# A change to a kernel

A Trainium2 kernel in raw Bass. Each change is traced through the code before it is run; then its result is given, and at the end why.

## The inputs

From the reference program:

~~~python
D_MODEL = 1024
BATCH = 1
SEQ = 2048
DEPTH = 1
HEAD_DIM = 64
MIX_WIDTH = D_MODEL
FOX_HEADS = (MIX_WIDTH // 2) // HEAD_DIM
SWA_Q_HEADS = (MIX_WIDTH // 2) // HEAD_DIM
SWA_KV_HEADS = 2
SWA_GROUP = SWA_Q_HEADS // SWA_KV_HEADS
WINDOW = 128
Q_BLOCK = 128
ROPE_THETA = 10000.0
RMS_EPS = 1e-6
FOX_W = FOX_HEADS * HEAD_DIM
SWA_W = SWA_Q_HEADS * HEAD_DIM
SWA_KV_W = SWA_KV_HEADS * HEAD_DIM
IN_SIZES = (FOX_W, FOX_W, FOX_W, FOX_HEADS, FOX_W, SWA_W, SWA_KV_W, SWA_KV_W, SWA_W)
IN_WIDTH = FOX_W * 4 + FOX_HEADS + SWA_W * 2 + SWA_KV_W * 2
N_META = 16
MIX_WIDTH_2 = D_MODEL
ATTN_WIDTH = MIX_WIDTH_2 // 2
HGRN_WIDTH = MIX_WIDTH_2 - ATTN_WIDTH
ATTN_HEADS = 8
ATTN_HEAD_DIM = ATTN_WIDTH // ATTN_HEADS
KV_RANK = 128
IDX_HEADS = 4
IDX_DIM = 64
TOPK_MAX = 256
HGRN_EXPAND = 128
HGRN_HEADS = HGRN_WIDTH // HGRN_EXPAND
HGRN_CHUNK = 64
REL_BUCKETS = 32
REL_MAX_DIST = 128
DN_ALPHA = (2 * DEPTH) ** 0.25
DN_BETA = (8 * DEPTH) ** -0.25
EPS = 1e-6
def setup_inputs(seed=0):
    out = dict(first_inputs(seed))
    for name, value in second_inputs(seed + 1).items():
        if name != "x":
            out[name + "_2"] = value
    return out
def setup_inputs(seed=0):
    import zlib
    import numpy as np
    out = dict(_drawn_inputs(seed))
    spreads = {}
    factors = {'sinks': 8.0,
     'meta_tokens_2': 6.66,
     'rel_bias_2': 8.0,
     'kv_norm_g_2': 8.0,
     'hgrn_norm_g_2': 2.851,
     'ln_b_2': 2.676}
    for name, (base, spread) in spreads.items():
        noise = np.random.default_rng([zlib.crc32(name.encode()), seed]).standard_normal(out[name].shape)
        drawn = base * np.exp(spread * noise) if base else spread * noise
        out[name] = __import__('jax').numpy.asarray(drawn.astype(out[name].dtype))
    for name, factor in factors.items():
        out[name] = (out[name] * factor).astype(out[name].dtype)
    return out
~~~

## The kernel

This version passes the check below. Parts that the changes do not touch are left out, as marked.

~~~python
import numpy as np
from contextlib import ExitStack
import concourse.bass as bass
from concourse import mybir
F32 = mybir.dt.float32
F32R = mybir.dt.float32r
BF16 = mybir.dt.bfloat16
I32 = mybir.dt.int32
ALU = mybir.AluOpType
ACT = mybir.ActivationFunctionType
AX = mybir.AxisListType
ds = bass.ds
P = 128
S = 2048
# ... lines 15 to 21 left out
class Tally:
    def __init__(self, eng, sem):
        self.eng, self.sem, self.at, self.lap, self.base = eng, sem, 0, 0, 0
    def up(self, ins):
        ins.then_inc(self.sem, 1)
        self.at += 1
        return ins
    def settle(self):
        self.eng.wait_ge(self.sem, self.lap + self.at)
    def enter(self, i, per):
        self.base, self.per, self.lap = self.at, per, i * per
# ... lines 33 to 43 left out
    def sem(self, name):
        self.used.append(self.nc.alloc_semaphore(name=name))
        return self.used[-1]
# ... lines 47 to 52 left out
def stage_modulate(nc, used, x, c, c_act, w_ada, b_ada, g_pre, hT, positions, inv_freq, turns, first_weights):
# ... lines 54 to 60 left out
    with ExitStack() as own:
# ... lines 62 to 66 left out
        ident, ones = m.sb("identA", [P, P]), m.sb("onesA", [P, 1])
# ... lines 68 to 88 left out
        s_const = m.sem("a_constants_made")
# ... lines 90 to 126 left out
        def _(gp):
# ... lines 128 to 131 left out
            gp.affine_select(out=ident[:], in_=ident[:], compare_op=ALU.not_equal, fill=1.0, base=0,
                             pattern=[[-1, P]], channel_multiplier=1).then_inc(s_const, 1)
# ... lines 134 to 183 left out
        def _(v):
# ... lines 185 to 226 left out
            v.sem_inc(s_ang, 1)
            add_weights(4)
            add_weights(5)
            v.wait_ge(s_const, 1)
# ... lines 231 to 271 left out
        def _(pe):
            pe.wait_ge(s_vec, 48)
            pe.wait_ge(s_const, 1)
            pe.matmul(pvec[:, 0:4 * DC], lhsT=vectors[:], rhs=ident[0:4 * DC, 0:4 * DC], start=True, stop=True).then_inc(s_flat, 1)
# ... lines 276 to 300 left out
        self.before = before
# ... lines 302 to 311 left out
def stage_project(nc, used, tag, hT, w, jobs, forget=None, first_weights=None, gate=None, ahead=None, stored=None):
# ... lines 313 to 316 left out
    with ExitStack() as own:
# ... lines 318 to 322 left out
        if any(j.pieces is not None for j in jobs):
# ... lines 324 to 328 left out
        if forget is not None:
            f_src, b_fgate, cum2 = forget
            tri, ones, ident = (m.sb(tag + x, [P, P]) for x in ("tri", "ones", "ident"))
# ... lines 332 to 445 left out
        def _(gp):
            def split(job, n, pl):
# ... lines 448 to 457 left out
                gp.sem_inc(s_tick, 1)
# ... lines 459 to 462 left out
            def constants():
# ... lines 464 to 471 left out
                own_.up(gp.affine_select(out=ident[:], in_=ident[:], compare_op=ALU.not_equal, fill=1.0, base=0,
                                         pattern=[[-1, P]], channel_multiplier=1))
                own_.up(gp.affine_select(out=tri[:], in_=ones[:], compare_op=ALU.is_ge, fill=0.0, base=0,
                                         pattern=[[1, P]], channel_multiplier=-1))
                own_.settle()
                gp.sem_inc(s_tri, 1)
            sweep(gp, split, ((1, constants),))
        @block.tensor
        def _(pe):
# ... lines 481 to 501 left out
            def turn_cum():
                pe.wait_ge(s_cum, 1)
                pe.transpose(pC[:, 2], f_hi[:].bitcast(F32), ident[:])
                pe.transpose(pC[:, 3], f_lo[:], ident[:]).then_inc(s_turn, 1)
# ... lines 506 to 557 left out
        def _(v):
# ... lines 559 to 581 left out
            def run_forget():
# ... lines 583 to 597 left out
                v.sem_inc(s_cum, 1)
# ... lines 599 to 627 left out
HD = 64
H = 8
def make_masks(gp, own_, ident, mask_diag=None, mask_prev=None):
    own_.up(gp.memset(ident, 0.0))
    own_.settle()
    own_.up(gp.affine_select(out=ident, in_=ident, compare_op=ALU.not_equal, fill=1.0, base=0,
                             pattern=[[-1, P]], channel_multiplier=1))
    for mk, op_base in ((mask_diag, 0), (mask_prev, 1)):
# ... lines 636 to 639 left out
        if op_base == 0:
            own_.up(gp.affine_select(out=mk, in_=mk, compare_op=ALU.is_ge, fill=NEG, base=0,
                                     pattern=[[-1, P]], channel_multiplier=1))
        else:
            own_.up(gp.affine_select(out=mk, in_=mk, compare_op=ALU.is_gt, fill=NEG, base=0,
                                     pattern=[[1, P]], channel_multiplier=-1))
# ... lines 646 to 667 left out
    n_ = lambda s: tag + s
# ... lines 669 to 821 left out
        own_ = Tally(v, s_dve)
# ... lines 823 to 882 left out
def stage_turn(nc, used, rows, meta, blocks, hT_meta, HT, stored, ahead):
    NB = 4
    with ExitStack() as own:
        m = Memory(nc, own, used)
        ident = m.sb("identT", [P, P])
# ... lines 888 to 894 left out
        s_m, s_const, s_gp = m.sem("t_meta_loaded"), m.sem("t_identity"), m.sem("t_pool_own")
# ... lines 896 to 912 left out
        def _(gp):
# ... lines 914 to 916 left out
            gp.affine_select(out=ident[:], in_=ident[:], compare_op=ALU.not_equal, fill=1.0, base=0,
                             pattern=[[-1, P]], channel_multiplier=1).then_inc(s_const, 1)
        @block.tensor
        def _(pe):
            pe.wait_ge(s_const, 1)
# ... lines 922 to 982 left out
def stage_recur(nc, used, QH, FH, FHm, IV, IVm, first, norm_g, RR, lift, room, next_queries):
# ... lines 984 to 1009 left out
    for step, h in seq:
        if step in range(NL + 1) or step == "norm":
            order[step, h] = grid
            grid += 1
        elif step in ("values", "turn", "update", "out"):
# ... lines 1015 to 1049 left out
    with ExitStack() as own:
# ... lines 1051 to 1068 left out
        ident = m.sb("identG", [P, P])
# ... lines 1070 to 1086 left out
        s_ident, s_zero, s_const, s_gp, s_dve = (m.sem("g_" + n) for n in ("identity", "products_blank", "constants", "pool_own", "dve_own"))
# ... lines 1088 to 1116 left out
        def _(sp):
# ... lines 1118 to 1149 left out
            def store_lifted(k, what, n):
# ... lines 1151 to 1153 left out
                elif what in ("high", "low"):
# ... lines 1155 to 1158 left out
                elif what == "values":
# ... lines 1160 to 1162 left out
            for step, h in seq:
# ... lines 1164 to 1169 left out
                if (step, h) == ("turn", GH - 1):
                    sp.wait_ge(s_mv, GH)
                    for half in (slice(0, HD), slice(HD, P)):
# ... lines 1173 to 1186 left out
        def _(gp):
            own_ = Tally(gp, s_gp)
            own_.up(gp.memset(ident[:], 0.0))
# ... lines 1190 to 1192 left out
            own_.up(gp.affine_select(out=ident[:], in_=ident[:], compare_op=ALU.not_equal, fill=1.0, base=0,
                                     pattern=[[-1, P]], channel_multiplier=1))
            own_.settle()
            own_.up(gp.tensor_copy(sel[:, 0, :], ident[:]))
            own_.settle()
            gp.sem_inc(s_ident, 1)
            own_.up(gp.memset(ones[:], 1.0))
            own_.up(gp.tensor_scalar(minus[:], ident[:], -1.0, None, ALU.mult))
            own_.settle()
            gp.sem_inc(s_zero, 1)
            for l in range(1, 5):
# ... lines 1204 to 1208 left out
                own_.up(gp.affine_select(out=view, in_=view, compare_op=ALU.is_ge, fill=0.0, base=0,
                                         pattern=[[-2 * w, nb], [0, 2 * w]], channel_multiplier=1))
                own_.settle()
                own_.up(gp.affine_select(out=view, in_=view, compare_op=ALU.is_gt, fill=0.0, base=w,
                                         pattern=[[2 * w, nb], [0, 2 * w]], channel_multiplier=-1))
# ... lines 1214 to 1216 left out
                gp.sem_inc(s_const, 1)
# ... lines 1218 to 1232 left out
        def _(act):
# ... lines 1234 to 1240 left out
            def take_lifted(k, what, n):
# ... lines 1242 to 1246 left out
                elif what == "turn_uk":
                    act.activation(uk[:].rearrange("p j d -> p (j d)"), pL[:], ACT.Copy).then_inc(s_lx, 1)
                    act.wait_ge(s_const, 4)
# ... lines 1250 to 1252 left out
                elif what == "squares":
# ... lines 1254 to 1261 left out
                elif what == "values":
# ... lines 1263 to 1279 left out
            for step, h in seq:
# ... lines 1281 to 1291 left out
                elif step == "prepare":
# ... lines 1293 to 1296 left out
                elif step == "values":
# ... lines 1298 to 1303 left out
                elif step == "turn":
# ... lines 1305 to 1310 left out
                elif step == "out":
# ... lines 1312 to 1323 left out
                elif step == "norm":
# ... lines 1325 to 1334 left out
                elif step in range(1, NL + 1) and WIDE[step - 1] > MERGED:
# ... lines 1336 to 1345 left out
                elif step not in ("prepare", "keys", "queries"):
# ... lines 1347 to 1349 left out
        def _(v):
# ... lines 1351 to 1361 left out
            def level(l, h):
                b, u = h % 2, order[l, h]
                w = WIDE[l - 1]
                if l == 0 or w <= MERGED:
                    if l == 0 and h < 2:
                        v.wait_ge(s_zero, 1)
                    if l and h == 0:
                        v.wait_ge(s_const, l)
                    for g in range(NG):
                        v.wait_ge(s_lv[g], u + 1)
                        to = AT[b][:, columns(g)].rearrange("p (c t) -> p c t", t=P)
                        if l == 0:
                            last = v.tensor_tensor(to, pG[:, g], ident[:].unsqueeze(1).to_broadcast([P, 4, P]), ALU.mult)
# ... lines 1375 to 1388 left out
            for at, (step, h) in enumerate(seq):
# ... lines 1390 to 1400 left out
                elif (step, h) == ("prepare", 0):
# ... lines 1402 to 1412 left out
                elif step == "prepare":
# ... lines 1414 to 1417 left out
                elif step == "keys" and h:
# ... lines 1419 to 1422 left out
                elif step == "queries":
# ... lines 1424 to 1429 left out
                elif step == "update":
# ... lines 1431 to 1449 left out
                elif step == "norm":
# ... lines 1451 to 1458 left out
        def _(pe):
            def beside(step, h, spot):
# ... lines 1461 to 1467 left out
                elif what == "turn_uk":
                    for j in range(4):
                        last = pe.transpose(pL[:, j * P:(j + 1) * P], uk[:, j, :], ident[:])
                elif what == "squares":
# ... lines 1472 to 1474 left out
                elif what == "high":
# ... lines 1476 to 1478 left out
                elif what == "low":
# ... lines 1480 to 1500 left out
            for step, h in seq:
                b = h % 2
                if step in range(NL + 1):
# ... lines 1504 to 1507 left out
                    elif step == 0:
                        pass
                    elif step == 1:
# ... lines 1511 to 1526 left out
                elif step == "values":
                    pe.wait_ge(s_vl, 32 * rank("values", h) + 32)
                    products(step, h, lambda k, t, c: pe.transpose(pX[:, k, c, :], VT[:, tile(t)], ident[:]))
# ... lines 1530 to 1532 left out
                    pe.transpose(pM[0:NMETA, P:2 * P], VT[:, S:E], ident[:]).then_inc(s_mv, 1)
                elif step == "turn":
                    pe.wait_ge(s_kup, level_rank(NL, h) + 1)
                    products(step, h, lambda k, t, c: pe.transpose(pX[:, k, c, :], KS[b][:, tile(t)], ident[:]))
                    pe.wait_ge(s_mkc, rank(step, h))
                    pe.wait_ge(s_mvc, 2 * (h // 2) + 2)
                    pe.transpose(pM[0:NMETA, 0:P], KS[b][:, S:E], ident[:]).then_inc(s_mk, 1)
                elif step == "update":
# ... lines 1541 to 1548 left out
                elif step == "out":
# ... lines 1550 to 1560 left out
                elif step == "norm":
# ... lines 1562 to 1571 left out
QB4 = 512
NJ = S // QB4
class Head:
    def __init__(self, z, g, v, q=None, k=None, raw=None, cum=None, sink=None):
        self.z, self.g, self.v, self.q, self.k = z, g, v, q, k
        self.raw, self.cum, self.sink = raw, cum, sink
        self.local = raw is not None
class Sweep:
    def __init__(self, heads, meta):
        self.heads, self.meta = heads, meta
        self.units, self.chunks, self.blocks = [], [], []
        self.unit0, self.chunk0, self.chunk_of = [], [], []
        self.head_unit0, self.head_chunk0, self.head_block0 = [], [], []
        for h in range(len(heads)):
# ... lines 1586 to 1588 left out
            for j in range(NJ):
                self.unit0.append(len(self.units))
                self.chunk0.append(len(self.chunks))
# ... lines 1592 to 1599 left out
        self.chunk0.append(len(self.chunks))
        self.head_unit0.append(len(self.units))
        self.lead = max(len(self.tiles(h, NJ - 1)) for h in range(len(heads))) + 5
# ... lines 1603 to 1613 left out
        for B, unit in enumerate(self.unit0[:-1]):
            last = done[self.chunk0[B + 1] - 1]
# ... lines 1616 to 1620 left out
    def parts(self, h, i):
        return 1 if self.heads[h].local else -(-self.seen(i) // QB4)
    def tiles(self, h, j):
        if self.heads[h].local:
            return range(max(0, 4 * j - 1), 4 * j + 4)
        return range(-(-self.seen(4 * j + 3) // P))
    def columns(self, h, j, kt):
        if self.heads[h].local:
            return max(0, kt - 4 * j) * P, min(QB4, (kt - 4 * j + 2) * P)
        return max(0, kt * P - self.meta - j * QB4), QB4
# ... lines 1631 to 1634 left out
def mask_tile_col(j, kt):
    return max(0, kt * P - NMETA - j * QB4) // P * P
MASK_TILES = [(j, kt) for j in range(NJ) for kt in range(4 * j + 5)]
MASK_WIDTHS = [QB4 - mask_tile_col(j, kt) for j, kt in MASK_TILES]
# ... lines 1639 to 1643 left out
def stage_attend(nc, used, tag, heads, NB, lent, ahead, late=(), rel=None, turns=None, sinks=None, follow=None):
    meta = 0 if rel is None else NMETA
    sw = Sweep(heads, meta)
    NH, NK, U, NBL = len(heads), meta + S, len(sw.units), len(sw.blocks)
    NKT = -(-NK // P)
    PVLAG, TAIL, SR, PR = (2, 10, 3, 3) if rel is None else (3, 11, 3, 4)
    HALF, GATES, OUTS = QB4 // 2, 4, 4 if rel is None else 2
    local_no = {h: n for n, h in enumerate(h for h in range(NH) if heads[h].local)}
    plain_no = {h: sum(1 for g in range(h) if g % NB == h % NB and not heads[g].local)
                for h in range(NH) if not heads[h].local}
    sink_no = {B: n for n, B in enumerate(B for B in range(NBL) if heads[sw.blocks[B][0]].local)}
    sink_block = {n: B for B, n in sink_no.items()}
    with ExitStack() as own:
        m = Memory(nc, own, used)
        n_ = lambda s: tag + s
        ident = m.sb(n_("ident"), [P, P])
        identb = m.sb(n_("identb"), [P, P], BF16)
        ident_r = m.sb(n_("identr"), [P, P], F32R)
        QA, QL = ([m.sb(n_(f"{x}{b}"), [P, S], F32R) for b in range(NB)] for x in ("QA", "QL"))
        KA, KL = ([m.sb(n_(f"{x}{b}"), [P, NK], F32R) for b in range(NB)] for x in ("KA", "KL"))
        vv = m.sb(n_("vv"), [P, NB, NKT, P])
        PT = m.sb(n_("PT"), [P, PR, QB4])
        mxc = m.sb(n_("mxc"), [P, 2, 4, NJ + 1])
        Mx = m.sb(n_("Mx"), [P, 4 if rel is None else 1, P], F32R)
        Mx_columns = Mx[:, :, 96] if rel is None else Mx[:, 0].rearrange("p (r c) -> p r c", r=4)[:, :, 0]
        zz = m.sb(n_("zz"), [P, GATES, QB4])
        w, oz = (m.sb(n_(x), [P, 2, HALF]) for x in ("w", "oz"))
        G = m.sb(n_("G"), [P, OUTS, HALF])
        if rel is None:
            maskf = m.sb(n_("maskf"), [P, 2, 2, P])
            mask = m.sb(n_("mask"), [P, 2, 2, P], BF16)
            last_mask = m.sb(n_("lastmask"), [P, QB4], BF16)
            junk = maskf[:].rearrange("p z a b -> p (z a b)").bitcast(BF16).rearrange("p (z k) -> p z k", z=2)
        else:
# ... lines 1678 to 1680 left out
            junk = m.sb(n_("junk"), [P, 2, QB4], BF16)
            biasf = m.sb(n_("biasf"), [P, 2, 2, BAND])
            bias = m.sb(n_("bias"), [P, 2, 3, BAND], F32R)
        if local_no:
            cosT, sinT, rqs, rks = (lent[:, 2 * z:2 * z + 2].rearrange("p a b -> p (a b)") for z in range(4))
            rq, rk = (m.sb(n_(x), [P, S]) for x in ("rq", "rk"))
            snk, snk8 = m.sb(n_("snk"), [P, H]), m.sb(n_("snk8"), [P, H])
            es = m.sb(n_("es"), [P, 2, QB4])
            only = m.sb(n_("only"), [P, P])
        pM = m.ps(n_("pM"), [P, 2, QB4])
        pS = m.ps(n_("pS"), [P, SR, QB4])
# ... lines 1692 to 1697 stand in the diff
        s_hi = [m.sem(n_(f"high_parts_loaded{b}")) for b in range(NB)]
        s_lo = [m.sem(n_(f"low_parts_loaded{b}")) for b in range(NB)]
        s_cum = [m.sem(n_(f"cum_loaded{b}")) for b in range(NB)]
        s_v = [m.sem(n_(f"values_loaded{b}")) for b in range(NB)]
        s_z = [m.sem(n_(f"gates_loaded{b}")) for b in range(GATES)]
# ... lines 1703 to 1716 left out
        if local_no:
            s_tab, s_rk = m.sem(n_("turn_tables_loaded")), m.sem(n_("raw_keys_loaded"))
            s_snk = m.sem(n_("sinks_loaded"))
            s_es = m.sem(n_("sink_exponentials"))
        lower, upper = slice(0, HD), slice(HD, P)
# ... lines 1722 to 1731 left out
        def chunk_keys(h, j, r, c):
            i = 4 * j + r
            if heads[h].local:
                return max(0, i - 1) * P, (i + 1) * P
            return c * QB4, min((c + 1) * QB4, sw.seen(i))
        def near(i, c, wd):
            first = i * P - BACK
            a, b = max(first, c * QB4, 0), min(first + BAND, c * QB4 + wd)
            return (a - c * QB4, a - first, b - a) if b > a else None
        def near_turned(j, kt):
            first = kt * P - NMETA
            a, b = max(first, j * QB4), min(first + BAND, (j + 1) * QB4)
            return (a - j * QB4, a - first, b - a) if b > a else None
        if follow is not None:
            def pieces(b):
                return [t[b][:, z * D:(z + 1) * D] for t in (QA, QL, KA, KL) for z in range(2)]
# ... lines 1748 to 1752 left out
            programs = follow(m, OutPlace(
                pieces(gone), pieces(going), parts[0:2], parts[2:4], rq[:].rearrange("p (b k t) -> p b k t", b=2, k=DC),
                rk[:].rearrange("p (b d) -> p b d", b=2), zz[:].rearrange("p (b a) k -> p b (a k)", b=2),
                es[:].rearrange("p a b -> p (a b)"),
# ... lines 1757 to 1759 left out
        def _(sp):
            def load_head(h):
                b, hd = h % NB, heads[h]
# ... lines 1763 to 1772 left out
                if not hd.local:
                    if rel is None:
                        sp.dma_start(QA[b][lower].bitcast(F32), hd.q[0]).then_inc(s_hi[b], 16)
                    sp.dma_start(KA[b][lower].bitcast(F32), hd.k[0]).then_inc(s_hi[b], 16)
                if hd.cum is not None:
                    if h < NB:
                        sp.wait_ge(s_blank[b], 1)
                    sp.dma_start(KA[b][HD:HD + 2, :].bitcast(F32), hd.cum).then_inc(s_cum[b], 16)
# ... lines 1781 to 1789 left out
            def load_values(h):
# ... lines 1791 to 1793 left out
                if meta:
                    sp.dma_start(vv[0:NMETA, b, NT, 0:HD], heads[h].v[NT * P:E]).then_inc(s_v[b], 16)
                sp.dma_start(vv[:, b, 0:NT, 0:HD], heads[h].v[0:NT * P].rearrange("(t p) d -> p t d", p=P)
# ... lines 1797 to 1802 left out
            def store(B):
                h, j = sw.blocks[B]
                sp.wait_ge(s_norm, B + 1)
                for z, half in enumerate((lower, upper)):
                    at = j * QB4 + z * HALF
                    sp.dma_start(heads[h].g[:, at:at + HALF], G[half, B % OUTS]).then_inc(s_st[B % OUTS], 16)
# ... lines 1809 to 1812 left out
            def load_turned_masks(j):
                tiles = list(sw.tiles(0, j))
                first, last = MASK_AT[j, 0], MASK_AT[j, tiles[-1]]
                nk, end = sw.keys(j, tiles[-1]), last + QB4 - mask_tile_col(j, tiles[-1])
                sp.dma_start(mkt[:, first:last], MKT[:, first:last]).then_inc(s_mt[j], 16)
                sp.dma_start(mkt[0:nk, last:end], MKT[0:nk, last:end]).then_inc(s_mt[j], 16)
            if local_no:
                sp.dma_start(snk[:], sinks.to_broadcast([P, H])).then_inc(s_snk, 16)
# ... lines 1821 to 1832 left out
            for h in range(1, NB):
                load_head(h)
                load_values(h)
                if local_no and h == 1:
# ... lines 1837 to 1840 left out
            for B in range(NBL):
# ... lines 1842 to 1848 left out
                if (h, j) == ((NH - 1, 0) if follow is None else (NH - 3, 2)):
                    sp.wait_ge(s_part, 2 * (NH - 1 if rel is not None else len(local_no)))
# ... lines 1851 to 1860 left out
                return
            for b in range(OUTS):
                sp.wait_ge(s_st[b], 32 * (NBL // OUTS))
        @block.gpsimd
        def _(gp):
            own_ = Tally(gp, s_gp)
# ... lines 1867 to 1891 stand in the diff
            def ones_beside_values(b):
                step(gp.memset(vv[:, b, :, HD:P], 1.0))
                gp.sem_inc(s_ones[b], 1)
            def blank(b):
                step(gp.memset(KA[b][HD:P, :].bitcast(F32), 0.0))
                step(gp.memset(KA[b][96:97, :].bitcast(F32), -1.0))
                gp.sem_inc(s_blank[b], 1)
                step(gp.memset(QA[b][HD:P, :].bitcast(F32), 0.0))
                if heads[0].cum is not None:
                    step(gp.memset(QA[b][HD:HD + 2, :].bitcast(F32), 1.0))
                gp.sem_inc(s_blank[b], 1)
# ... lines 1903 to 1911 left out
            PIECES = [slice(at, at + QB4) for at in range(0, S, QB4)]
# ... lines 1913 to 1920 left out
            def load_raw(h):
                q, k = heads[h].raw
                for dst, src, sem in ((rk, k, s_rk), (rq, q, s_rq)):
                    if src is not None:
                        for z in range(4):
                            row = HD // 2 * (z % 2)
                            gp.dma_start(dst[z * 32:z * 32 + 32, :], src[row:row + 32]).then_inc(sem, 16)
                for dst, src, sem in ((rks, k, s_rk), (rqs, q, s_rq)):
                    if src is not None:
                        for z in range(4):
                            row = HD // 2 * (1 - z % 2)
                            gp.dma_start(dst[z * 32:z * 32 + 32, :], src[row:row + 32]).then_inc(sem, 16)
            def split_local(h):
                n, b = local_no[h], h % NB
                if n == 0:
                    gp.wait_ge(s_tab, 128)
                if heads[h].raw[1] is not None:
# ... lines 1938 to 1943 left out
                else:
                    gp.wait_ge(s_blank[b], 2)
                for at in PIECES:
                    own_.up(gp.tensor_copy(QA[b][lower, at], rq[lower, at]))
                    own_.up(gp.tensor_copy(KA[b][lower, at], rk[lower, at]))
                own_.settle()
                gp.sem_inc(s_part, 1)
# ... lines 1951 to 1956 left out
                for at in PIECES:
                    own_.up(gp.tensor_tensor(QL[b][lower, at], rq[lower, at], QA[b][lower, at].bitcast(F32), ALU.subtract))
# ... lines 1959 to 1962 left out
                gp.sem_inc(s_part, 1)
            def split_queries(h):
# ... lines 1965 to 1968 left out
                for at in PIECES:
                    own_.up(gp.tensor_copy(QA[b][lower, at], rq[lower, at]))
                own_.settle()
                gp.sem_inc(s_part, 1)
                for at in PIECES:
                    own_.up(gp.tensor_copy(QL[b][upper, at], rq[upper, at]))
                for at in PIECES:
                    own_.up(gp.tensor_tensor(QL[b][lower, at], rq[lower, at], QA[b][lower, at].bitcast(F32), ALU.subtract))
                own_.settle()
                gp.sem_inc(s_part, 1)
# ... lines 1979 to 1984 stand in the diff
            if locals_:
                gp.wait_ge(s_lo[0], 64)
                load_raw(locals_[0])
            for h in range(NH if rel is not None else 0):
                split_bias(h)
# ... lines 1990 to 2003 left out
        def _(pe):
            def max_scores(n):
                h, j, r, c = sw.chunks[n]
                b, i, hd = h % NB, 4 * j + r, heads[h]
                k0, k1 = chunk_keys(h, j, r, c)
                wd = k1 - k0
                if n == sw.head_chunk0[h]:
                    if hd.local:
                        pe.wait_ge(s_part, 2 * local_no[h] + 1)
                    elif rel is None:
                        pe.wait_ge(s_hi[b], 32 * plain_no[h] + 32)
                    else:
                        if h >= 1:
                            pe.wait_ge(s_part, 2 * h - 1)
                        pe.wait_ge(s_hi[b], 16 * plain_no[h] + 16)
# ... lines 2019 to 2031 stand in the diff
                last = pe.matmul(bank, lhsT=QA[b][0:96, i * P:(i + 1) * P], rhs=KA[b][0:96, k0:k1],
                                 start=True, stop=True)
                if rel is not None and near(i, c, wd):
                    to, frm, k = near(i, c, wd)
                    last = pe.matmul(pM[:, n % 2, to:to + k], lhsT=ident_r[:], rhs=bias[:, b, 0, frm:frm + k],
                                     start=False, stop=True, skip_group_check=True)
# ... lines 2038 to 2043 stand in the diff
                    last = pe.matmul(pR[:, r], lhsT=Mx[:, r], rhs=ident_r[:], start=True, stop=True)
                last.then_inc(s_tr, 1)
            def scores(u):
                h, j, kt = sw.units[u]
                hd, b, B, k = heads[h], h % NB, h * NJ + j, u % SR
# ... lines 2049 to 2054 stand in the diff
                    if j == 0:
                        if hd.local:
                            pe.wait_ge(s_part, 2 * local_no[h] + 2)
                        elif rel is None:
                            pe.wait_ge(s_lo[b], 64 * plain_no[h] + 64)
                        else:
# ... lines 2061 to 2067 left out
                keys, queries = slice(kt * P, kt * P + nk), slice(j * QB4 + c0, j * QB4 + c1)
                bank = pS[0:nk, k, c0:c1]
                pe.matmul(bank, lhsT=KA[b][:, keys], rhs=QA[b][:, queries], start=True, stop=False)
                last = pe.matmul(bank, lhsT=KL[b][:, keys], rhs=QL[b][:, queries], start=False, stop=True)
                if hd.local:
                    a = P if kt == 4 * j - 1 else 0
                    near_mask = mask[:, 1].rearrange("p a b -> p (a b)")[:, a:a + c1 - c0]
                    last = pe.matmul(bank, lhsT=identb[:], rhs=near_mask, start=False, stop=True, skip_group_check=True)
                elif rel is None and kt >= 4 * j:
                    last = pe.matmul(pS[:, k, c0:c0 + P], lhsT=identb[:], rhs=mask[:, 1, 0], start=False, stop=True,
                                     skip_group_check=True)
                if rel is not None:
                    if near_turned(j, kt):
                        to, frm, wd = near_turned(j, kt)
                        for z in (1, 2):
                            last = pe.matmul(pS[0:nk, k, to:to + wd], lhsT=ident_r[:, 0:nk], rhs=bias[:, b, z, frm:frm + wd],
                                      start=False, stop=True, skip_group_check=True)
                last.then_inc(s_sc, 1)
            def values(u):
# ... lines 2087 to 2095 left out
                        pe.wait_ge(s_v[b], (32 if meta else 16) * (h // NB + 1))
                if heads[h].local and u == sw.unit0[B]:
                    n = sink_no[B]
                    pe.wait_ge(s_es, n + 1)
                    pe.matmul(pO[:, B % 2], lhsT=only[:], rhs=es[:, n % 2], start=True, stop=True)
                pe.wait_ge(s_ex if rel is None else s_masked, u + 1)
# ... lines 2102 to 2108 stand in the diff
                for n in chunks_at(u):
                    max_scores(n)
                if 0 <= u < U:
                    scores(u)
                if 0 <= u - PVLAG < U:
                    values(u - PVLAG)
# ... lines 2115 to 2117 left out
        def _(act):
# ... lines 2119 to 2126 left out
            def max_rows(B):
                h, j = sw.blocks[B]
                act.wait_ge(s_tr, B + 1)
                if rel is None:
                    last = act.activation(QA[h % NB][96:P, j * QB4:(j + 1) * QB4], pR[96:P].rearrange("p a b -> p (a b)"),
                                          ACT.Copy)
                else:
                    for r in range(4):
                        at = j * QB4 + r * P
                        last = act.activation(QA[h % NB][96:97, at:at + P], pR[32 * r:32 * r + 1, 0], ACT.Copy)
                last.then_inc(s_mr, 1)
            def load_gate(B):
# ... lines 2139 to 2142 left out
                for half in (lower, upper):
                    act.dma_start(zz[half, B % GATES], heads[h].z[:, j * QB4:(j + 1) * QB4]).then_inc(s_z[B % GATES], 16)
            def gate(B):
                h, j = sw.blocks[B]
                act.wait_ge(s_z[B % GATES], 32 * (B // GATES) + 32)
                act.activation(zz[upper, B % GATES], zz[upper, B % GATES], ACT.Exp, scale=-1.0).then_inc(s_ez, 1)
            def sink(B):
                h, j = sw.blocks[B]
                if heads[h].local:
# ... lines 2152 to 2157 stand in the diff
            if rel is not None:
                for j in range(NJ):
                    at = slice(j * QB4, (j + 1) * QB4)
                    act.activation(QA[0][lower, at], rq[lower, at], ACT.Copy).then_inc(s_fh, 1)
                for j in range(NJ):
                    at = slice(j * QB4, (j + 1) * QB4)
# ... lines 2164 to 2166 left out
            act.wait_ge(s_const, 1)
# ... lines 2168 to 2184 left out
        def _(v):
            own_ = Tally(v, s_dve)
            def take_max(n):
# ... lines 2188 to 2192 left out
                if rel is not None:
                    at = OFF[i] + i * NMETA + c * QB4
                    seen = chosen[:, at:at + wd]
                elif heads[h].local:
                    seen = mask[:, 0].rearrange("p a b -> p (a b)")[:, 2 * P - wd:2 * P]
                elif c == sw.parts(h, i) - 1:
                    seen = last_mask[:, QB4 - wd:QB4]
# ... lines 2200 to 2213 left out
                p = PT[0:nk, u % PR, c0:c1]
                v.scalar_tensor_tensor(p, p, CAP, mkt[0:nk, at + c0:at + c1], ALU.min, ALU.mult).then_inc(s_masked, 1)
            def max_columns(B):
                h, j = sw.blocks[B]
                v.wait_ge(s_mx, sw.chunk0[B + 1])
# ... lines 2219 to 2225 stand in the diff
                    v.sem_inc(s_stat, 1)
                    return
                runs = [(r, sw.parts(h, 4 * j + r)) for r in range(4)]
                for n in sorted(set(p for _, p in runs)):
                    a, b = min(r for r, p in runs if p == n), max(r for r, p in runs if p == n) + 1
# ... lines 2231 to 2247 left out
            def finish(B):
                v.wait_ge(s_oz, B + 1)
                if B >= OUTS:
                    v.wait_ge(s_st[B % OUTS], 32 * (B // OUTS))
                own_.settle()
# ... lines 2253 to 2276 stand in the diff
                    masked(u - 1)
                for n in chunks_at(u):
                    h, j = sw.chunks[n][0:2]
                    if rel is not None and h == 0 and n == sw.chunk0[j]:
                        v.wait_ge(s_mk[j], 64)
                    take_max(n)
                    if n + 1 in sw.chunk0:
                        max_columns(sw.chunk0.index(n + 1) - 1)
# ... lines 2285 to 2299 left out
def stage_choose(nc, used, blocks, hT_meta, HT, w, strips, QI, KW, MK, MKT, first_weights, next_head):
    CH = 512
    FREE = TOPK // P
    NQ = NT - FREE
# ... lines 2304 to 2312 left out
    for n, (z, s) in enumerate(tiles):
        if n in (NS - 2, NS):
            products += [(n, 2 * z), (n + 1, 2 * z), (n, 2 * z + 1), (n + 1, 2 * z + 1)]
        elif n not in (NS - 1, NS + 1):
# ... lines 2317 to 2345 left out
    def runs(i, kt0):
        j, out = i // 4, []
        for z, kt in enumerate(group(i, kt0)):
            at = MASK_AT[j, kt] + i % 4 * P - mask_tile_col(j, kt)
            if out and keys_of(i, kt) == P and at - out[-1][1] == out[-1][2] * QB4:
# ... lines 2351 to 2357 left out
    with ExitStack() as own:
# ... lines 2359 to 2362 left out
        ident, causal = m.sb("identI", [P, P]), m.sb("causalI", [P, P])
        identb = m.sb("identbI", [P, P], BF16)
# ... lines 2365 to 2367 left out
        found, key, cand, low, mask = (m.sb(n + "I", [P, NQ], I32) for n in ("found", "key", "cand", "low", "msk"))
        ones, bits = m.sb("onesbI", [P, NQ], I32), m.sb("bitsI", [P, BITS], I32)
        T, count, want, bump, quota = (m.sb(n + "I", [P, NQ]) for n in ("T", "count", "want", "bump", "quota"))
# ... lines 2371 to 2383 left out
        s_first = m.sem("c_first_weights_high")
# ... lines 2385 to 2390 left out
        s_in, s_const, s_gp, s_dve, s_act = (m.sem("i_" + n) for n in (
# ... lines 2392 to 2409 left out
        def wait_mask(eng, i):
            if i < FREE:
                eng.wait_ge(s_const, 1)
# ... lines 2413 to 2467 left out
        def _(gp):
            own_ = Tally(gp, s_gp)
            make_masks(gp, own_, ident[:], causal[:])
            for ins in (gp.tensor_copy(identb[:], ident[:]), gp.memset(mk_free[:], 0.0)):
# ... lines 2472 to 2480 left out
            gp.sem_inc(s_const, 1)
# ... lines 2482 to 2516 left out
            gp.sem_inc(s_bits, 1)
# ... lines 2518 to 2525 left out
        def _(pe):
# ... lines 2527 to 2555 left out
            def turn_mask(n):
# ... lines 2557 to 2560 left out
                for kt in group(i, kt0):
                    rows = keys_of(i, kt)
                    last = pe.matmul(pS[0:rows, n % 4 // 2, n % 2, (kt - kt0) * P:(kt - kt0 + 1) * P],
                                     lhsT=mk(i)[:, kt * P:kt * P + rows], rhs=identb[:], start=True, stop=True)
                last.then_inc(s_mt, 1)
            for p in range(NP_):
                product(p)
                if p == LATER:
                    pe.wait_ge(s_const, 1)
                    pe.wait_ge(s_in, 16)
                    for t in range(NT):
                        last = pe.transpose(pS[:, 1, 1, t * IH:(t + 1) * IH], w_T[:, t * P:(t + 1) * P],
                                            ident[0:IH, 0:IH])
# ... lines 2574 to 2583 left out
        def _(act):
# ... lines 2585 to 2608 left out
            def mask_out(n):
# ... lines 2610 to 2627 left out
                for z, at, many, rows in runs(i, kt0):
# ... lines 2629 to 2631 left out
                    to = MKT[:, at:at + (many - 1) * QB4 + P]
                    to = bass.AP(to.tensor, to.offset, [list(to.ap[0]), [QB4, many], [1, P]])
# ... lines 2634 to 2639 left out
            act.activation(w_part[0][0][:], early[:], ACT.Copy).then_inc(s_first, 1)
# ... lines 2641 to 2652 left out
            for r in range(BITS):
# ... lines 2654 to 2661 left out
                act.sem_inc(s_counted, 1)
# ... lines 2663 to 2677 left out
        def _(v):
            own_ = Tally(v, s_dve)
            def step(ins):
                own_.up(ins)
                own_.settle()
            v.wait_ge(s_first, 1)
# ... lines 2684 to 2703 left out
            v.wait_ge(s_const, 1)
# ... lines 2705 to 2731 left out
            for r in range(BITS):
                if r:
                    step(v.tensor_tensor(T[:].bitcast(I32), found[:], bits[:, r:r + 1].to_broadcast([P, NQ]), ALU.bitwise_xor))
                v.sem_inc(s_cand, 1)
# ... lines 2736 to 2740 left out
                step(v.tensor_tensor(mask[:], count[:], want[:], ALU.is_le))
                step(v.copy_predicated(found[:], mask[:], T[:].bitcast(I32)))
# ... lines 2743 to 2748 left out
            step(v.tensor_tensor(mask[:], count[:], bump[:], ALU.is_ge))
# ... lines 2750 to 2753 left out
            step(v.tensor_tensor(low[:], low[:], mask[:], ALU.add))
            step(v.tensor_scalar(cand[:], key[:], 16, None, ALU.logical_shift_right))
            step(v.tensor_scalar(mask[:], low[:], 16, None, ALU.logical_shift_right))
            step(v.tensor_tensor(cand[:], cand[:], mask[:], ALU.add))
# ... lines 2758 to 2763 left out
            for i in ROWS[FREE:]:
# ... lines 2765 to 2776 left out
                v.sem_inc(s_take, 1)
SCRATCH_ROW = H * HD
def build_program(nc, x, c, positions, w_ada, b_ada, g_pre, w_in, b_fgate, sinks, w_out, g_post, meta_tokens,
                  rel_bias, lb_raw, w_in_2, kv_norm_g, w_uk, w_uv, hgrn_norm_g, w_out_2, ln_g, ln_b,
                  inv_freq, buckets, buckets_turned, out):
    def rows_of(t, h):
        return t[h * HD:(h + 1) * HD]
    def scratch(name, shape, dt=F32):
        return nc.dram_tensor("scratch_" + name, shape, dt, kind="Internal").ap()
    def lent_weights(w, to, sems, first=0):
# ... lines 2787 to 2793 left out
    VF, QKB = scratch("vf", (S, HALF + H + 2 * HD)), scratch("qkb", (HALF + 2 * HD, S))
    cum2 = scratch("cum", (2, H + 1, S))
    turns = scratch("turns", (3, 32, S))
    GT = scratch("gated", (2 * HALF, S))
    with ExitStack() as first:
        gate_row = first.enter_context(nc.sbuf_tensor("gate_row", [P, D], F32))
        with ExitStack() as rows:
            hT = [rows.enter_context(nc.sbuf_tensor(n, [P, DC, S], F32R)) for n in ("hT_high", "hT_low")]
            wide = (HALF + H + 2 * HD) // 2
# ... lines 2803 to 2816 left out
        def plain(h):
            return Head(rows_of(ZT, h), rows_of(GT, h), VF[:, h * HD:(h + 1) * HD], q=[rows_of(t, h) for t in QK],
# ... lines 2819 to 2824 left out
        heads = [plain(0), plain(1)]
# ... lines 2826 to 2923 left out
~~~

## The check

Each version is built for the chip and then run in the instruction-level simulator with its race detector on. The run must end, and the outputs must be finite and agree with the reference within bounds. A version can fail by a data race, a semaphore race, a deadlock, NaN or inf, wrong values, a read of memory that it has not written, or a refusal by the build. The simulator fills memory that was never written with NaN and refuses most reads of bytes that still belong to an earlier tile.

## Change 1, to the kernel above

~~~diff
--- before.py
+++ after.py
@@ -1692,6 +1692,7 @@
         pR = m.ps(n_("pR"), [P, 4, P])
         pO = m.ps(n_("pO"), [P, 2, QB4])
         s_const = m.sem(n_("constants_made"))
+        s_first, s_later = m.sem(n_("first_block_blanks")), m.sem(n_("later_blanks"))
         s_gp, s_dve = m.sem(n_("pool_own")), m.sem(n_("dve_own"))
         s_blank = [m.sem(n_(f"blank_rows{b}")) for b in range(NB)]
         s_ones = [m.sem(n_(f"ones_beside_values{b}")) for b in range(NB)]
@@ -1867,25 +1868,34 @@
             def step(ins):
                 own_.up(ins)
                 own_.settle()
-            step(gp.memset(Mx[:].bitcast(F32), 0.0))
-            step(gp.memset(ident[:], 0.0))
-            step(gp.affine_select(out=ident[:], in_=ident[:], compare_op=ALU.not_equal, fill=1.0, base=0,
-                                  pattern=[[-1, P]], channel_multiplier=1))
-            step(gp.tensor_copy(identb[:], ident[:]))
-            step(gp.tensor_copy(ident_r[:], ident[:]))
-            if rel is None:
+            def identities():
+                step(gp.memset(ident[:], 0.0))
+                step(gp.affine_select(out=ident[:], in_=ident[:], compare_op=ALU.not_equal, fill=1.0, base=0,
+                                      pattern=[[-1, P]], channel_multiplier=1))
+                step(gp.tensor_copy(identb[:], ident[:]))
+                step(gp.tensor_copy(ident_r[:], ident[:]))
+            if rel is not None:
+                step(gp.memset(Mx[:].bitcast(F32), 0.0))
+                identities()
+                gp.sem_inc(s_const, 1)
+            else:
                 step(gp.memset(maskf[:], 0.0))
                 for z, part, sign, op in ((0, 1, 1, ALU.is_ge), (0, 0, -1, ALU.is_gt), (1, 0, -1, ALU.is_ge), (1, 1, 1, ALU.is_gt)):
                     step(gp.affine_select(out=maskf[:, z, part], in_=maskf[:, z, part], compare_op=op, fill=NEG, base=0,
                                           pattern=[[-sign, P]], channel_multiplier=sign))
-                step(gp.tensor_copy(mask[:], maskf[:]))
                 step(gp.memset(last_mask[:], 0.0))
                 step(gp.tensor_copy(last_mask[:, QB4 - P:QB4], maskf[:, 0, 1]))
-            if local_no:
-                step(gp.memset(es[:], 0.0))
-                step(gp.memset(only[:], 0.0))
-                step(gp.memset(only[96:97, HD:P], 1.0))
-            gp.sem_inc(s_const, 1)
+                step(gp.tensor_copy(mask[:], maskf[:]))
+                step(gp.memset(Mx[:].bitcast(F32), 0.0))
+                gp.sem_inc(s_const, 1)
+                identities()
+                gp.sem_inc(s_const, 1)
+                step(gp.memset(QA[0][HD:P, QB4:].bitcast(F32), 0.0))
+                step(gp.memset(QA[0][HD:HD + 2, QB4:].bitcast(F32), 1.0))
+                gp.sem_inc(s_later, 1)
+                gp.wait_ge(s_blank[0], 1)
+                step(gp.memset(KA[0][96:97, :].bitcast(F32), -1.0))
+                gp.sem_inc(s_later, 1)
             if rel is not None:
                 step(gp.memset(QA[0][HD:P, :].bitcast(F32), 0.0))
                 gp.sem_inc(s_blank[0], 1)
@@ -1979,6 +1989,10 @@
             locals_ = sorted(local_no)
             if rel is None:
                 ones_beside_values(0)
+                step(gp.memset(es[:], 0.0))
+                step(gp.memset(only[:], 0.0))
+                step(gp.memset(only[96:97, HD:P], 1.0))
+                gp.sem_inc(s_const, 1)
                 for b in range(1, NB):
                     blank(b)
                     ones_beside_values(b)
@@ -2019,13 +2033,17 @@
                         if h < NB:
                             pe.wait_ge(s_blank[b], 2)
                     if hd.cum is not None:
-                        if h < NB:
+                        if h == 0:
+                            pe.wait_ge(s_first, 1)
+                        elif h < NB:
                             pe.wait_ge(s_blank[b], 2)
                         pe.wait_ge(s_cum[b], 16 * (h // NB) + 16)
                     if rel is not None:
                         pe.wait_ge(s_bias, 2 * h + 1)
                 if rel is not None and h == 0 and n == sw.chunk0[j]:
                     pe.wait_ge(s_fh, j + 1)
+                if rel is None and n == sw.chunk0[1]:
+                    pe.wait_ge(s_later, 1)
                 if n >= 2:
                     pe.wait_ge(s_mx, n - 1)
                 bank = pM[:, n % 2, 0:wd]
@@ -2038,6 +2056,8 @@
                 last.then_inc(s_max, 1)
             def turn_max(B):
                 pe.wait_ge(s_stat, B + 1)
+                if B == 0 and rel is None:
+                    pe.wait_ge(s_const, 2)
                 if B:
                     pe.wait_ge(s_mr, B)
                 for r in range(4 if rel is None else 1):
@@ -2049,6 +2069,8 @@
                 (c0, c1), nk = sw.columns(h, j, kt), sw.keys(j, kt)
                 if u == sw.unit0[B]:
                     pe.wait_ge(s_mr, B + 1)
+                    if u == 0 and rel is None:
+                        pe.wait_ge(s_later, 2)
                     if rel is not None and h == 0:
                         pe.wait_ge(s_fh, NJ + j + 1)
                         pe.wait_ge(s_fl, j + 1)
@@ -2102,7 +2124,8 @@
                 pe.matmul(pO[:, B % 2, c0:c1], lhsT=vv[0:nk, b, kt, :], rhs=PT[0:nk, u % PR, c0:c1],
                           start=(kt == 0 and not heads[h].local), stop=(heads[h].local or u + 1 == sw.unit0[B + 1]),
                           skip_group_check=heads[h].local).then_inc(s_pv, 1)
-            pe.wait_ge(s_const, 1)
+            if rel is not None:
+                pe.wait_ge(s_const, 1)
             for u in steps():
                 if turned_at(u) is not None:
                     turn_max(turned_at(u))
@@ -2152,6 +2175,8 @@
                     n = sink_no[B]
                     if n >= 2:
                         act.wait_ge(s_pv, sw.unit0[sink_block[n - 2]] + 1)
+                    if n == 0:
+                        act.wait_ge(s_const, 3)
                     act.wait_ge(s_mr, B + 1)
                     act.activation(es[96:P, n % 2], QA[h % NB][96:P, j * QB4:(j + 1) * QB4].bitcast(F32), ACT.Exp,
                                    bias=snk[96:P, heads[h].sink:heads[h].sink + 1], scale=-0.125).then_inc(s_es, 1)
@@ -2219,7 +2244,10 @@
                 if B:
                     v.wait_ge(s_tr, B)
                 if heads[h].local:
-                    n = sink_no[B]
+                    if sink_no[B] == 0:
+                        v.wait_ge(s_snk, 16)
+                        own_.up(v.tensor_scalar(snk8[:], snk[:], 8.0, None, ALU.mult))
+                        own_.settle()
                     own_.up(v.tensor_tensor(Mx_columns, mxc[:, B % 2, :, 0],
                                             snk8[:, heads[h].sink:heads[h].sink + 1].to_broadcast([P, 4]), ALU.max))
                     own_.settle()
@@ -2253,24 +2281,18 @@
                 v.tensor_tensor(G[:, B % OUTS], oz[:, B % 2], w[:, B % 2], ALU.mult).then_inc(s_norm, 1)
             own_.up(v.memset(KA[0][HD:P, :].bitcast(F32), 0.0))
             own_.settle()
-            v.memset(KA[0][96:97, :].bitcast(F32), -1.0).then_inc(s_blank[0], 1)
             if rel is None:
-                own_.up(v.memset(QA[0][HD:P, :].bitcast(F32), 0.0))
-                own_.settle()
-                if heads[0].cum is not None:
-                    own_.up(v.memset(QA[0][HD:HD + 2, :].bitcast(F32), 1.0))
-                    own_.settle()
                 v.sem_inc(s_blank[0], 1)
+                own_.up(v.memset(QA[0][HD:P, 0:QB4].bitcast(F32), 0.0))
+                own_.settle()
+                v.memset(QA[0][HD:HD + 2, 0:QB4].bitcast(F32), 1.0).then_inc(s_first, 1)
             else:
+                v.memset(KA[0][96:97, :].bitcast(F32), -1.0).then_inc(s_blank[0], 1)
                 for j in range(NJ):
                     at = slice(j * QB4, (j + 1) * QB4)
                     v.wait_ge(s_fh, j + 1)
                     v.tensor_tensor(QL[0][lower, at], rq[lower, at], QA[0][lower, at].bitcast(F32), ALU.subtract
                                     ).then_inc(s_fl, 1)
-            if local_no:
-                v.wait_ge(s_snk, 16)
-                own_.up(v.tensor_scalar(snk8[:], snk[:], 8.0, None, ALU.mult))
-                own_.settle()
             v.wait_ge(s_const, 1)
             for u in steps():
                 if rel is not None and 0 <= u - 1 < U:
~~~

### Trace

**1. The hunks, in order.**
- Hunk 1 adds semaphores `s_first` and `s_later`.
- Hunk 2 reorders Pool's constants: `identities()` becomes a helper. With `rel` None, the order is masks, `Mx`, `s_const`=1, identities, `s_const`=2, `QA[0][64:128, 512:]`, `s_later`=1, a wait on `s_blank[0]`, `KA[0]` row 96, `s_later`=2.
- Hunk 3 moves the `es` and `only` memsets after `ones_beside_values(0)`, ending in `s_const`=3.
- Hunk 4: PE's head 0 waits `s_first` in place of `s_blank[0]`≥2; chunk `sw.chunk0[1]` waits `s_later`≥1.
- Hunk 5: `turn_max(0)` waits `s_const`≥2.
- Hunk 6: `scores(0)` waits `s_later`≥2.
- Hunk 7: PE's opening `s_const` wait stays only for `rel`.
- Hunk 8: ACT's `sink` with n == 0 waits `s_const`≥3.
- Hunk 9 moves `snk8` into `max_columns` at the first local block.
- Hunk 10: Vector blanks `KA[0][64:128]`, and `QA[0][64:128, 0:512]` only.

**2. Semaphore totals, `rel` None.** `s_blank[0]` used to reach 2; now only Vector's `v.sem_inc(s_blank[0], 1)` raises it. Does a wait for 2 remain? In `max_scores`, `if h < NB: pe.wait_ge(s_blank[b], 2)` under the `else:` serves `rel` only, since `elif rel is None` precedes it. Under `hd.cum`, `if h == 0` takes `s_first` and the `elif h < NB` sees b = h ≥ 1, where `blank(b)` still gives 2. `sp.wait_ge(s_blank[b], 1)` is met by 1.

One more wait stands in `split_local`: `else: gp.wait_ge(s_blank[b], 2)`. Lines 1938 to 1943 above it are left out, so the `if` it belongs to is not certain. Head 0 is `plain(0)`, so a local head on b = 0 has h ≥ NB; a first-use guard would never ask for 2 there. Nothing printed shows a hang.

**3. Semaphore totals, `rel` set.** Pool's `gp.sem_inc(s_blank[0], 1)` after its `QA` memset and Vector's `v.memset(KA[0][96:97, :]...).then_inc(s_blank[0], 1)` make 2. `s_const` reaches 1, which is what PE, Vector and ACT wait for. `s_first` and `s_later` get neither an increment nor a wait. The order `Mx` then `identities()` is the old one.

**4. Can Pool's new wait form a cycle?** Pool stops at `gp.wait_ge(s_blank[0], 1)`. Vector raises that after one memset and `own_.settle()`, with no printed wait on Pool before it; its `v.wait_ge(s_const, 1)` comes afterwards, and Pool has already given that. PE's `s_const`≥2 and `s_later` waits look only at Pool's straight-line prologue. ACT's `s_const`≥3 comes after `ones_beside_values(0)`, which waits only on itself. No cycle.

**5. `KA[0]`, row by row.** Vector zeroes rows 64–127 and settles before the increment. SP's cum load writes rows 64–65 after `s_blank[0]`≥1. Pool writes row 96 after the same wait, so zero and −1.0 are ordered; rows 64–65 and 96 are disjoint. `max_scores` reads `KA[b][0:96]`, rows 0–95, so row 96 is not needed yet. Rows 66–95 come from Vector: PE waits `s_first`, raised by a Vector memset issued after the `KA` settle, so this is a completed write. `scores` reads all 128 rows. Its first trip, u = 0, is `unit0[0]`, so `pe.wait_ge(s_later, 2)` runs before the first such read; later units follow in PE order.

**6. `QA[0]`, block 0.** Vector zeroes `[64:128, 0:512]`, settles, writes ones on rows 64–65 and increments `s_first` from that memset. PE's chunks 0 up to `chunk0[1]` have i = 0..3, columns 0–511, all covered. ACT's `max_rows(0)` then writes rows 96–127 of those columns after `s_tr`; that chain is Vector `s_first` → PE → `s_max`/`s_stat` → PE → `s_tr`. The write-after-write is ordered.

**7. `QA[0]`, blocks 1 to 3.** Pool writes columns 512–2047: zeros, settle, ones on rows 64–65, settle, `s_later`=1. `n == sw.chunk0[1]` is the first chunk with i = 4, column 512; the test sits outside the head-start branch, so it runs there. `max_rows(1)` overwrites rows 96–127 of columns 512–1023 only after `s_tr`=2, which PE raises past that wait. The last block, j = 3, is covered by the same program order. The split at `QB4` leaves neither gap nor overlap. SP's `QA` loads use rows 0–63. Could ones be missing? The dropped `heads[0].cum` test matters only without a cum; head 0 is `plain(0)`, whose remaining arguments are left out, and the old PE code took its cum wait by the same field.

**8. Is anything read before its identity exists?** PE no longer waits for `s_const` at the start. `max_scores` without `rel` reads only `QA` and `KA`. `turn_max(0)` reads `Mx` and `ident_r` after `s_const`≥2. `scores` reads `identb` and `mask`; it waits `s_mr`≥1, which needs `s_tr`, so PE has already passed `turn_max(0)`.

**9. Vector's mask reads.** `take_max` reads `mask` and `last_mask`; both are written before `s_const`=1. `junk` aliases `maskf` for `rel` None. The last Pool read of `maskf` is now `tensor_copy(mask[:], maskf[:])`, settled before `s_const`=1, so Vector's scratch writes cannot overtake it. `Mx` zeroing is also before it, so `Mx_columns` writes land after the zeros.

**10. `es` and `only`.** Pool's zeroing of `es` and the three-way `only` settle before `s_const`=3. ACT's first `sink` waits for 3 before writing `es[96:P, 0]`; n = 1 and later follow on ACT's queue. PE's `values` reads `only` and `es` after `s_es`≥1, which ACT raises only past that wait. `es` and `only` exist only if `local_no`; the None path has local heads by its sink code, while the list itself is left out.

**11. `snk8`.** `sink_no[B] == 0` names the earliest local block, and blocks reach `max_columns` in chunk order. There Vector waits `s_snk`≥16, one DMA's full count, which the Trainium skill's page on DMA bandwidth and descriptors gives as proof that everything landed. It computes, settles, then reads `snk8`: the settle closes the same-engine read-after-write that the skill's VectorE page calls unsafe without a semaphore. The removed `n` is not used in the rest of that branch. ACT reads `snk` in `sink(B)` after `s_mr` B+1, hence after `s_stat`, hence after Vector's wait.

**12. Pool's neighbours and legality.** Every new Pool memset goes through `step`, which settles, so no pair rests on order between the Q7 cores. All operands are SBUF, starting at partitions 0, 64 or 96, with 4-byte views. Two more semaphores are small; the total cannot be formed.

**13. Weighing.** No certain or possible fault was found. The riskiest new access is PE's full-height read of `KA[0]` row 96, written late by Pool; `pe.wait_ge(s_later, 2)` closes it. The remaining doubt is the left-out condition above `gp.wait_ge(s_blank[b], 2)`. The forecast is a pass.

Verdict before the run: it passes the check (chance of passing: 88 in 100).

### Result

The version passed the check. It also gave the right result on a Trainium2 chip.

## Why change 1 passed

A near version failed with a semaphore race:

~~~text
SemaphoreRace: Pool (I-4918) increments semaphore 185:f_blank_rows0 from 1 to 2 and is not ordered after SP (I-4452)'s wait for it >= 1, which can be met by DVE (I-12602) (incremented it to 1) and also by this update: on hardware the wait may pass after either.
~~~

From that version to this one:

~~~diff
--- before.py
+++ after.py
@@ -1692,5 +1692,6 @@
         pR = m.ps(n_("pR"), [P, 4, P])
         pO = m.ps(n_("pO"), [P, 2, QB4])
-        s_const, s_first = m.sem(n_("constants_made")), m.sem(n_("first_block_blanks"))
+        s_const = m.sem(n_("constants_made"))
+        s_first, s_later = m.sem(n_("first_block_blanks")), m.sem(n_("later_blanks"))
         s_gp, s_dve = m.sem(n_("pool_own")), m.sem(n_("dve_own"))
         s_blank = [m.sem(n_(f"blank_rows{b}")) for b in range(NB)]
@@ -1892,7 +1893,8 @@
                 step(gp.memset(QA[0][HD:P, QB4:].bitcast(F32), 0.0))
                 step(gp.memset(QA[0][HD:HD + 2, QB4:].bitcast(F32), 1.0))
-                gp.sem_inc(s_blank[0], 1)
+                gp.sem_inc(s_later, 1)
+                gp.wait_ge(s_blank[0], 1)
                 step(gp.memset(KA[0][96:97, :].bitcast(F32), -1.0))
-                gp.sem_inc(s_blank[0], 1)
+                gp.sem_inc(s_later, 1)
             if rel is not None:
                 step(gp.memset(QA[0][HD:P, :].bitcast(F32), 0.0))
@@ -2042,5 +2044,5 @@
                     pe.wait_ge(s_fh, j + 1)
                 if rel is None and n == sw.chunk0[1]:
-                    pe.wait_ge(s_blank[0], 2)
+                    pe.wait_ge(s_later, 1)
                 if n >= 2:
                     pe.wait_ge(s_mx, n - 1)
@@ -2069,5 +2071,5 @@
                     pe.wait_ge(s_mr, B + 1)
                     if u == 0 and rel is None:
-                        pe.wait_ge(s_blank[0], 3)
+                        pe.wait_ge(s_later, 2)
                     if rel is not None and h == 0:
                         pe.wait_ge(s_fh, NJ + j + 1)
~~~

`s_blank[0]` gates SP's cum load into `KA[0]` rows 64 and 65, through `sp.wait_ge(s_blank[b], 1)`. That load must follow Vector's zeroing of `KA[0][HD:P]`. In this version, with `rel` None, the only increment is Vector's `v.sem_inc(s_blank[0], 1)` after the settle, so a value of 1 means the zeros have landed.

In the near version Pool raised `s_blank[0]` twice more, for the later `QA[0]` columns and for row 96, with no wait on Vector before either. The message names this: Pool (I-4918) raises it from 1 to 2, and SP's wait (I-4452) can be met by DVE (I-12602) or by Pool. On Pool's increment alone SP could load the cum rows before Vector zeroes them. The rule, that a wait must not be meetable by an increment ordered neither after the wait nor after the increments it counts, fits the message.

The differing lines move Pool's two steps to `s_later`, which Pool alone raises, and point PE's waits at values 1 and 2. The added `gp.wait_ge(s_blank[0], 1)` also orders Pool's row 96 write after Vector's zeros; the near version lacked that order, a likely second hazard that its message does not name.

In the kernel before the change, with `rel` None, Vector made both increments, in order.

The trace in hindsight. The forecast was right. Step 2 holds the deciding fact, "now only Vector's `v.sem_inc(s_blank[0], 1)` raises it", but uses it only to check that the value each wait asks for is reached, never to ask whether a second engine's increment could meet SP's wait. Step 5 closes row 96 by the right wait.

A slip: step 10's "three-way `only`". `only` gets two memsets; three counts the one of `es`.

Steps 2, 7 and 10 lean on left-out lines: the condition above `gp.wait_ge(s_blank[b], 2)`, the arguments of `plain`, and the list of heads. The pass settles in the simulator that the first does not hang; the chip run gave the right result too.

To carry over. When a change moves part of an engine's set-up to another engine, list every engine that increments each shared semaphore, and check that no lower wait on it can be met by the newcomer's increment; here a semaphore raised by Pool alone and a wait on Vector's increment kept it right.
